# Final RMS normalisation and output store spread over the Vector, GpSimd and Scalar engines, with new completion semaphores for the left and right halves

A Trainium2 kernel in raw Bass, reviewed for correctness before it was run.

## The reference

~~~python
import jax, jax.numpy as jnp
from jax import lax
import numpy as np
D_MODEL = 1024
BATCH = 1
SEQ = 512
DEPTH = 1
EPS = 1e-6
SGU_CHUNK = 128
SGU_GROUPS = 8
SGU_WIDTH = D_MODEL
SGU_GROUP_DIM = SGU_WIDTH // SGU_GROUPS
GLA_HEADS = 4
GLA_DK = D_MODEL // 2
GLA_DV = D_MODEL
GLA_HEAD_DK = GLA_DK // GLA_HEADS
GLA_HEAD_DV = GLA_DV // GLA_HEADS
GLA_LOWRANK = 16
GLA_GATE_NORMALIZER = 16.0
GLA_CHUNK = 64
D_FF = -(-(8 * D_MODEL) // (3 * 256)) * 256
IN_SIZES = (SGU_WIDTH, SGU_WIDTH, GLA_DK, GLA_DK, GLA_DV, GLA_DV, GLA_LOWRANK, D_MODEL, D_MODEL)
IN_COLS = 2 * SGU_WIDTH + 2 * GLA_DK + 2 * GLA_DV + GLA_LOWRANK + 2 * D_MODEL
kernel_name = "hybrid_gmlp_gla_gated_merge"
def rms_norm(x, w):
    xf = x.astype(jnp.float32)
    y = xf * lax.rsqrt(jnp.mean(xf * xf, axis=-1, keepdims=True) + EPS)
    return (y * w.astype(jnp.float32)).astype(x.dtype)
def layer_norm(x, w, b):
    xf = x.astype(jnp.float32)
    mu = jnp.mean(xf, axis=-1, keepdims=True)
    var = jnp.mean(jnp.square(xf - mu), axis=-1, keepdims=True)
    y = (xf - mu) * lax.rsqrt(var + EPS)
    return (y * w.astype(jnp.float32) + b.astype(jnp.float32)).astype(x.dtype)
def chunked_sgu(u, v, ln_w, ln_b, w_s, b_s):
    B, S, _ = v.shape
    n = S // SGU_CHUNK
    v = layer_norm(v, ln_w, ln_b)
    vc = v.reshape(B, n, SGU_CHUNK, SGU_GROUPS, SGU_GROUP_DIM)
    mask = jnp.tril(jnp.ones((SGU_CHUNK, SGU_CHUNK), dtype=bool))
    w = jnp.where(mask[None], w_s, jnp.zeros_like(w_s)).astype(v.dtype)
    mixed = jnp.einsum('gts,bnsgc->bntgc', w, vc) + b_s.T.astype(v.dtype)[:, :, None]
    return u * mixed.reshape(B, S, SGU_WIDTH)
def gla(q, k, v, gk, r, norm_w):
    out_dtype = q.dtype
    B, S, _ = q.shape
    n = S // GLA_CHUNK
    def heads(t, d):
        return t.astype(jnp.float32).reshape(B, n, GLA_CHUNK, GLA_HEADS, d).transpose(0, 3, 1, 2, 4)
    qh = heads(q, GLA_HEAD_DK) * (GLA_HEAD_DK ** -0.5)
    kh = heads(k, GLA_HEAD_DK)
    vh = heads(v, GLA_HEAD_DV)
    g = heads(gk, GLA_HEAD_DK)
    b = jnp.cumsum(g, axis=3)
    b_last = b[:, :, :, -1:, :]
    q_dec = qh * jnp.exp(b)
    k_dec = kh * jnp.exp(-b)
    k_end = kh * jnp.exp(b_last - b)
    mask = jnp.tril(jnp.ones((GLA_CHUNK, GLA_CHUNK), dtype=bool))
    scores = jnp.einsum('bhntd,bhnsd->bhnts', q_dec, k_dec)
    scores = jnp.where(mask, scores, 0.0)
    o_intra = jnp.einsum('bhnts,bhnsv->bhntv', scores, vh)
    kv = jnp.einsum('bhnsd,bhnsv->bhndv', k_end, vh)
    decay = jnp.exp(b_last[:, :, :, 0, :])
    def step(state, inp):
        dec, kv_n = inp
        return dec[..., None] * state + kv_n, state
    s0 = jnp.zeros((B, GLA_HEADS, GLA_HEAD_DK, GLA_HEAD_DV), jnp.float32)
    _, s_prev = lax.scan(step, s0, (jnp.moveaxis(decay, 2, 0), jnp.moveaxis(kv, 2, 0)))
    s_prev = jnp.moveaxis(s_prev, 0, 2)
    o = o_intra + jnp.einsum('bhntd,bhndv->bhntv', q_dec, s_prev)
    o = o * lax.rsqrt(jnp.mean(o * o, axis=-1, keepdims=True) + EPS) * norm_w.astype(jnp.float32)
    o = o.transpose(0, 2, 3, 1, 4).reshape(B, S, GLA_DV)
    return (o * jax.nn.silu(r.astype(jnp.float32))).astype(out_dtype)
def setup_inputs(seed: int = 0) -> dict:
    key = jax.random.key(seed)
    ks = jax.random.split(key, 24)
    L = DEPTH
    nrm = jax.random.normal
    def dense(k, fan_in, fan_out):
        return nrm(k, (L, fan_in, fan_out), jnp.float32) * fan_in ** -0.5
    def gain(k, d):
        return 1.0 + 0.05 * nrm(k, (L, d), jnp.float32)
    return {
        "x": nrm(ks[0], (BATCH, SEQ, D_MODEL), jnp.float32),
        "norm1_w": gain(ks[1], D_MODEL),
        "w_in": dense(ks[2], D_MODEL, IN_COLS),
        "b_in": 0.02 * nrm(ks[3], (L, IN_COLS), jnp.float32),
        "sgu_ln_w": gain(ks[4], SGU_WIDTH),
        "sgu_ln_b": 0.02 * nrm(ks[5], (L, SGU_WIDTH), jnp.float32),
        "sgu_w": 0.5 * SGU_CHUNK ** -0.5 * nrm(ks[6], (L, SGU_GROUPS, SGU_CHUNK, SGU_CHUNK), jnp.float32),
        "sgu_b": 1.0 + 0.1 * nrm(ks[7], (L, SGU_GROUPS, SGU_CHUNK), jnp.float32),
        "w_gk2": dense(ks[8], GLA_LOWRANK, GLA_DK),
        "b_gk": 0.1 * nrm(ks[9], (L, GLA_DK), jnp.float32),
        "gla_norm_w": gain(ks[10], GLA_HEAD_DV),
        "w_branch_a": dense(ks[11], SGU_WIDTH, D_MODEL),
        "w_branch_b": dense(ks[12], GLA_DV, D_MODEL),
        "w_out": dense(ks[13], D_MODEL, D_MODEL),
        "norm2_w": gain(ks[14], D_MODEL),
        "w_ffn_gate": dense(ks[15], D_MODEL, D_FF),
        "w_ffn_up": dense(ks[16], D_MODEL, D_FF),
        "w_ffn_down": dense(ks[17], D_FF, D_MODEL),
        "final_norm_w": 1.0 + 0.05 * nrm(ks[18], (D_MODEL,), jnp.float32),
    }
def reference(x, norm1_w, w_in, b_in, sgu_ln_w, sgu_ln_b, sgu_w, sgu_b, w_gk2, b_gk,
              gla_norm_w, w_branch_a, w_branch_b, w_out, norm2_w, w_ffn_gate, w_ffn_up,
              w_ffn_down, final_norm_w):
    split_points = [int(s) for s in np.cumsum(IN_SIZES)[:-1]]
    h = x
    for l in range(DEPTH):
        xn = rms_norm(h, norm1_w[l])
        proj = xn @ w_in[l] + b_in[l]
        u, v, q, k, vg, r, g_lr, gate_a, gate_b = jnp.split(proj, split_points, axis=-1)
        ya = chunked_sgu(jax.nn.gelu(u), jax.nn.gelu(v), sgu_ln_w[l], sgu_ln_b[l], sgu_w[l], sgu_b[l])
        gk = jax.nn.log_sigmoid((g_lr @ w_gk2[l] + b_gk[l]).astype(jnp.float32)) / GLA_GATE_NORMALIZER
        yb = gla(q, k, vg, gk, r, gla_norm_w[l])
        merged = jax.nn.sigmoid(gate_a) * (ya @ w_branch_a[l]) + jax.nn.sigmoid(gate_b) * (yb @ w_branch_b[l])
        h = h + merged @ w_out[l]
        xn2 = rms_norm(h, norm2_w[l])
        h = h + (jax.nn.silu(xn2 @ w_ffn_gate[l]) * (xn2 @ w_ffn_up[l])) @ w_ffn_down[l]
    return rms_norm(h, final_norm_w)
_drawn_inputs = setup_inputs
def setup_inputs(seed=0):
    import zlib
    import numpy as np
    out = dict(_drawn_inputs(seed))
    spreads = {}
    factors = {'b_in': 3.514,
     'sgu_ln_w': 8.0,
     'sgu_ln_b': 38.011,
     'b_gk': 4.032,
     'gla_norm_w': 3.379,
     'sgu_b': 2.785,
     'norm2_w': 2.834}
    for name, (base, spread) in spreads.items():
        noise = np.random.default_rng([zlib.crc32(name.encode()), seed]).standard_normal(out[name].shape)
        drawn = base * np.exp(spread * noise) if base else spread * noise
        out[name] = __import__('jax').numpy.asarray(drawn.astype(out[name].dtype))
    for name, factor in factors.items():
        out[name] = (out[name] * factor).astype(out[name].dtype)
    return out
~~~

## The kernel before

This version passed the check below.

Parts that the change does not touch are left out, as marked.

~~~python
from contextlib import ExitStack
import numpy as np
import concourse.bass as bass
from concourse import mybir
ALU = mybir.AluOpType
ACT = mybir.ActivationFunctionType
F32 = mybir.dt.float32
F32R = mybir.dt.float32r
BF16 = mybir.dt.bfloat16
U8 = mybir.dt.uint8
P = 128
SEQ = 512
D = 1024
TT = SEQ // P
KD = D // P
HEADS = 4
DK = 128
DV = 256
CHUNK = 64
NCH = SEQ // CHUNK
GROUPS = 8
LOWRANK = 16
DFF = 2816
KF = DFF // P
EPS = 1e-6
GATE_NORM = 16.0
KV_BANKS = (2, 3, 5)
BLK = 2048
HALF = 512
C_U, C_V, C_Q, C_K, C_VG, C_R, C_LR, C_GA, C_GB = 0, 1024, 2048, 2560, 3072, 4096, 5120, 5136, 6160
B_VG = 0
B_QK = 8
B_RU = 12
B_MERGE = 20
B_OUT = 36
B_FFN = 40
FFN_IT = DFF // 256
PAIRS = FFN_IT - 1
HT = SEQ // 2
DOWN_BLKS = KF // 2
B_DOWN = B_FFN + 2
N_BLKS = B_DOWN + DOWN_BLKS
SKIPPED = 2 * PAIRS
K_QK, K_LR, K_R, K_U, K_GA, K_GB, K_BGK, K_GN, K_N1, K_N2, K_END = 0, 8, 9, 17, 25, 33, 41, 45, 47, 55, 63
WARM_UP = 17
KB = 1024
BASE = 16512
def build(nc, x, x_t, wstream, w_lr, cols, vbias, lnw, lnb, sgub, sgu_wt, w_gk2, ident_d, causal_d, finalw, out):
    with ExitStack() as ctx:
        def sb(name, kb, shape, dtype=F32):
            return nc.alloc_sbuf_tensor_at(name, shape, dtype, offset=BASE + int(kb * KB))
        def sem(name):
            return ctx.enter_context(nc.semaphore(name))
# ... lines 54 to 79 left out
        lnw_bc = sb("lnw_bc", 136, [P, D])
        lnb_bc = sb("lnb_bc", 140, [P, D])
        ya = sb("ya", 112, [P, KD, SEQ])
        yb = sb("yb", 128, [P, KD, SEQ])
        mg_hi = sb("mg_hi", 112, [P, KD, SEQ], F32R)
        mg_lo = sb("mg_lo", 128, [P, KD, SEQ], F32R)
        act = sb("act", 112, [P, KF, SEQ])
        qk = sb("qk", 144, [P, 2 * HEADS, SEQ])
        yb_hi = sb("yb_hi", 144, [P, KD, SEQ], F32R)
        yb_lo = sb("yb_lo", 160, [P, KD, SEQ], F32R)
        hx = sb("hx", 140, [P, KD, SEQ])
        tf = [sb(f"tf{n}", 124 + 4 * n, [P, 4, HT]) for n in range(4)]
        tb_hi = [sb(f"tb_hi{n}", 156 + 8 * n, [P, 4, HT], F32R) for n in range(3)]
        tb_lo = [sb(f"tb_lo{n}", 160 + 8 * n, [P, 4, HT], F32R) for n in range(3)]
        wp = [sb(f"wp{c}", 16 * c, [P, 2, KD, 2 * P]) for c in range(2)]
        SLOT = {"A11": 181, "S1": 189, "A22": 189, "S2": 197, "S4": 197, "S3": 32, "A12": 40}
        op_hi = {n: sb(f"{n}_hi", kb, [P, 2, 4, P], F32R) for n, kb in SLOT.items()}
        op_lo = {n: sb(f"{n}_lo", kb + 4, [P, 2, 4, P], F32R) for n, kb in SLOT.items()}
        sq_junk0 = sb("sq_junk0", 190, [P, D])
        sq_junk = sb("sq_junk", 160, [P, D])
        sq_junk2 = sb("sq_junk2", 176, [P, D])
        g = sb("g", 160, [P, HEADS, SEQ])
        cum = sb("cum", 168, [P, NCH, CHUNK])
        rest = sb("rest", 170, [P, NCH, CHUNK])
        expb = sb("expb", 172, [P, NCH, CHUNK])
        ah = [sb(f"ah{s}", 156 + 4 * s, [P, 2, SEQ], F32R) for s in range(2)]
        al = [sb(f"al{s}", 164 + 4 * s, [P, 2, SEQ], F32R) for s in range(2)]
        ken = sb("ken", 176, [P, TT, P])
        osq = sb("osq", 176, [P, SEQ])
        sct = sb("sct", 178, [P, TT, P])
        vst = sb("vst", 180, [P, TT, DV])
        vns = sb("vns", 184, [P, TT, DV])
        state = sb("state", 188, [P, TT - 1, DV])
        kx = sb("kx", 191, [P, TT, CHUNK])
        rs = sb("rs", 195, [P, SEQ])
        lr_raw = sb("lr_raw", 180, [P, KD, P])
        lr_w = sb("lr_w", 184, [P, KD, P], F32R)
        glr = sb("glr", 192, [P, SEQ], F32R)
        gk2_raw = sb("gk2_raw", 188, [P, HEADS * DK])
        gk2 = sb("gk2", 195, [P, HEADS * DK], F32R)
        zabs = sb("zabs", 180, [P, HEADS, SEQ])
        sg_a = sb("sg_a", 176, [P, 2, SEQ])
        sg_b = sb("sg_b", 180, [P, 2, SEQ])
# ... lines 123 to 143 left out
        acc = ctx.enter_context(nc.psum_tensor("acc", [P, 8, HALF], F32))
# ... lines 145 to 174 left out
        cum_ready, rest_ready, exp_ready, decayed = sem("cum_ready"), sem("rest_ready"), sem("exp_ready"), sem("decayed")
        staged, kend_turned, ken_ready = sem("staged"), sem("kend_turned"), sem("ken_ready")
        scores_done, sct_ready, kv_done, state_ready = sem("scores_done"), sem("sct_ready"), sem("kv_done"), sem("state_ready")
        mixed_done, mixed_biased, ya_ready = sem("mixed_done"), sem("mixed_biased"), sem("ya_ready")
        o_done, sq_ready, osq_ready, ms_done, osd_ready, orstd_ready, yb_scaled, yb_ready = (
            sem("o_done"), sem("sq_ready"), sem("osq_ready"), sem("ms_done"), sem("osd_ready"),
            sem("orstd_ready"), sem("yb_scaled"), sem("yb_ready"))
        y_hi_ready = sem("y_hi_ready")
        branch_done, branch_free, prod_ready, msum_ready, mg_hi_ready = (
            sem("branch_done"), sem("branch_free"), sem("prod_ready"), sem("msum_ready"), sem("mg_hi_ready"))
        gate_done, up_done, sil_ready, act_ready = sem("gate_done"), sem("up_done"), sem("sil_ready"), sem("act_ready")
        ah_ready, al_ready = sem("ah_ready"), sem("al_ready")
        k1_landed = [sem(f"k1_landed{c}") for c in range(2)]
        k2_landed = [sem(f"k2_landed{c}") for c in range(2)]
        a21_copied = sem("a21_copied")
        s_formed, op_high, s_low, plain_low = sem("s_formed"), sem("op_high"), sem("s_low"), sem("plain_low")
        t_formed, t_high, t_low = sem("t_formed"), sem("t_high"), sem("t_low")
        product_done, taken, joined = sem("product_done"), sem("taken"), sem("joined")
        silp_ready, pair_ready = sem("silp_ready"), sem("pair_ready")
        first_ms_ready = sem("first_ms_ready")
        h0_low = sem("h0_low")
        y_ready, y_stored = sem("y_ready"), sem("y_stored")
        block = ctx.enter_context(nc.Block())
        def wk(t, s):
            return t[s][:, :].rearrange("p (k n) -> p k n", k=KD)
        def wn(t, s):
            return t[s][:, :].rearrange("p (k n) -> p k n", k=2)
        @block.sync
        def _(sp):
            sp.dma_start(xw[:, 0:2, :], x_t[:, 0:2, :]).then_inc(xt_landed[0], 16)
            sp.dma_start(raw[0][:, 0:D], wstream[0][:, 0:D]).then_inc(first_half_landed, 16)
            sp.dma_start(raw[0][:, D:BLK], wstream[0][:, D:BLK]).then_inc(raw_landed[0], 16)
            sp.dma_start(xw[:, 2:4, :], x_t[:, 2:4, :]).then_inc(xt_landed[1], 16)
            sp.dma_start(raw[1][:, :], wstream[1]).then_inc(raw_landed[1], 16)
            for q in range(2, 4):
                sp.dma_start(xw[:, 2 * q:2 * q + 2, :], x_t[:, 2 * q:2 * q + 2, :]).then_inc(xt_landed[q], 16)
            sp.dma_start(swt[:, :, :], sgu_wt).then_inc(swt_landed, 16)
            for t in range(2):
                sp.dma_start(xn_in[:, t, :], x[t * P:(t + 1) * P, :]).then_inc(x_landed[t], 16)
            sp.wait_ge(block0_low, 1)
            with sp.Fori(1, B_DOWN // 2) as i:
                for s in range(2):
                    sp.wait_ge(hi_ready, i * 2 + (s - 1))
# ... lines 218 to 230 left out
            sp.wait_ge(lo_ready, B_DOWN)
            pair_weights(wstream[B_DOWN:B_DOWN + 2], 0)
            sp.wait_ge(up_done, 2)
            pair_weights(wstream[B_DOWN + 2:B_DOWN + 4], 1)
            with sp.Fori(1, PAIRS // 2) as i:
                for c in range(2):
                    pair_read((i, c - 1))
                    pair_weights(wstream[bass.ds(i * 4 + (B_DOWN + 2 * c), 2)], c)
            pair_read((None, PAIRS - 1))
            for s in range(2):
                sp.dma_start(raw[s][:, :], wstream[B_DOWN + SKIPPED + s]).then_inc(raw_landed[s], 16)
            with sp.Fori(B_DOWN // 2 + 1, N_BLKS // 2) as i:
                for s in range(2):
                    sp.wait_ge(hi_ready, i * 2 + (s - 1))
                    sp.wait_ge(lo_ready, i * 2 + (s - 1))
                    sp.dma_start(raw[s][:, :], wstream[bass.ds(i * 2 + (SKIPPED + s), 1)].rearrange("a p n -> (a p) n")
                                 ).then_inc(raw_landed[s], 16)
            sp.wait_ge(hi_ready, N_BLKS - 2)
            sp.wait_ge(lo_ready, N_BLKS - 2)
            sp.dma_start(raw[0][:, :], wstream[N_BLKS + SKIPPED - 1]).then_inc(raw_landed[0], 16)
            for t in range(TT - 1):
                sp.wait_ge(y_ready, 2 * t + 2)
                sp.dma_start(out[t * P:(t + 1) * P, :], h[:, t, :]).then_inc(y_stored, 16)
            for hf in range(2):
                sp.wait_ge(y_ready, 2 * TT - 1 + hf)
                hs = slice(hf * HALF, (hf + 1) * HALF)
                sp.dma_start(out[(TT - 1) * P:TT * P, hs], h[:, TT - 1, hs]).then_inc(y_stored, 16)
            sp.wait_ge(y_stored, 16 * (TT + 1))
        @block.gpsimd
        def _(pool):
            def low(b, s, landed):
                pool.wait_ge(raw_landed[s], landed)
                pool.wait_ge(hi_ready, b + 1)
                pool.tensor_tensor(w_lo[s][:, :], raw[s][:, :], w_hi[s][:, :], ALU.subtract).then_inc(lo_ready, 1)
            pool.wait_ge(raw_landed[0], 16)
            pool.wait_ge(hi_ready, 1)
            pool.tensor_tensor(w_lo[0][:, D:BLK], raw[0][:, D:BLK], w_hi[0][:, D:BLK], ALU.subtract).then_inc(lo_ready, 1)
            low(1, 1, 16)
            pool.wait_ge(swt_landed, 16)
            pool.affine_select(out=swt[:, :, :], in_=swt[:, :, :], compare_op=ALU.is_ge, fill=0.0, base=0,
                               pattern=[[0, GROUPS], [1, P]], channel_multiplier=-1).then_inc(swt_masked, 1)
            with pool.Fori(1, B_FFN // 2) as i:
                for s in range(2):
                    low(i * 2 + s, s, i * 16 + 16)
            low(B_FFN, 0, 8 * B_FFN + 16)
            for hf in range(2):
                pool.wait_ge(xt_hi_ready, 4 + hf + 1)
                pool.tensor_tensor(xt_lo[:, 4 * hf:4 * hf + 4, 0:P], hx[:, 4 * hf:4 * hf + 4, 0:P],
                                   xt_hi[:, 4 * hf:4 * hf + 4, 0:P], ALU.subtract).then_inc(h0_low, 1)
            low(B_FFN + 1, 1, 8 * B_FFN + 16)
            def plain(name, c, ks, cs, high):
                pool.wait_ge(op_high, high)
                pool.tensor_tensor(op_lo[name][:, :, :, :], wp[c][:, :, ks, cs], op_hi[name][:, :, :, :], ALU.subtract
                                   ).then_inc(plain_low, 1)
# ... lines 285 to 290 left out
            def gated_pair(p):
                pool.wait_ge(silp_ready, at(p, 1))
                pool.tensor_tensor(act[:, bass.ds(at(p, 2), 2), :].rearrange("p a (h t) -> p (a h) t", h=2),
                                   silp[:, :, :], cq[:, :, 1, :], ALU.mult).then_inc(pair_ready, 1)
            def pair(p, c, first=False, last=False):
                a12_low(c, at(p, 7, (5 if first else 4) - 7))
                if not first:
                    gated_pair((p[0], p[1] - 1))
                a22_low(c, at(p, 7, 6 - 7))
                if not last:
                    a11_low(1 - c, at(p, 7, 1))
            a11_low(0, 1)
            pair((None, 1), 0, first=True)
            with pool.Fori(1, PAIRS // 2) as i:
                for c in (1, 0):
                    pair((i, 1 - c), c)
            pair((None, PAIRS), 1, last=True)
            pool.wait_ge(product_done, 7 * PAIRS - 3)
            low(B_DOWN, 0, 8 * B_DOWN + 16)
            gated_pair((None, PAIRS))
            low(B_DOWN + 1, 1, 8 * B_DOWN + 16)
            with pool.Fori(B_DOWN // 2 + 1, N_BLKS // 2) as i:
                for s in range(2):
                    low(i * 2 + s, s, i * 16 + 16)
            low(N_BLKS - 1, 0, 16 * (N_BLKS // 2 + 1))
        @block.scalar
        def _(a):
            a.dma_start(par[:, :], cols).then_inc(par_landed, 16)
            a.dma_start(ident[:, :], ident_d).then_inc(ident_landed, 16)
            def high(b, s, landed):
                a.wait_ge(raw_landed[s], landed)
                a.activation(w_hi[s][:, :], raw[s][:, :], ACT.Copy).then_inc(hi_ready, 1)
            def high2(b, s, used, n):
                a.wait_ge(used, n)
                high(b, s, (b - s) * 8 + 16)
            def stats(src, t, junk, n0):
                a.activation(junk[:, :], src, ACT.Square, accum_out=ms[:, t:t + 1]).then_inc(sq_sum, 1)
                a.wait_ge(sq_sum, n0 + t + 1)
                a.activation(sd[:, t:t + 1], ms[:, t:t + 1], ACT.Sqrt, bias=eps, scale=1.0 / D).then_inc(sd_ready, 1)
            def split_turned(t):
                for hf in range(2):
                    a.wait_ge(turned_w, 2 * t + hf + 1)
                    ks, ts = slice(4 * hf, 4 * hf + 4), slice(t * P, (t + 1) * P)
                    a.activation(xt_hi[:, ks, ts], hx[:, ks, ts], ACT.Copy).then_inc(xt_hi_ready, 1)
            def x_high(q):
                a.wait_ge(weighed, 2 * q + 2)
                a.activation(xw_hi[:, 2 * q:2 * q + 2, :], xw[:, 2 * q:2 * q + 2, :], ACT.Copy).then_inc(xw_hi_ready, 1)
            x_high(0)
            a.wait_ge(first_half_landed, 16)
            a.activation(w_hi[0][:, 0:D], raw[0][:, 0:D], ACT.Copy).then_inc(first_half_hi, 1)
            a.wait_ge(raw_landed[0], 16)
            a.activation(w_hi[0][:, D:BLK], raw[0][:, D:BLK], ACT.Copy).then_inc(hi_ready, 1)
            x_high(1)
            high(1, 1, 16)
# ... lines 345 to 364 left out
            a.wait_ge(row_done, 1)
            a.activation(rms_row[:, :], bank[0][:, :], ACT.Copy).then_inc(row_ready, 1)
            for q in range(4):
                a.wait_ge(xw_scaled, 2 * q + 2)
                a.activation(xt_hi[:, 2 * q:2 * q + 2, :], xw[:, 2 * q:2 * q + 2, :], ACT.Copy).then_inc(xt_hi_ready, 1)
            a.wait_ge(lr_landed, 16)
            a.activation(lr_w[:, :, :], lr_raw[:, :, :], ACT.Copy).then_inc(lr_hi_ready, 1)
            a.wait_ge(gk2_landed, 16)
            a.activation(gk2[:, :], gk2_raw[:, :], ACT.Copy).then_inc(gk2_hi_ready, 1)
            for j in range(3):
                high2(6 + j, j % 2, block_used, 3 + j + 1)
            high2(9, 1, acc_done, 16)
            for t in range(TT):
                a.wait_ge(acc_free, 8 + 8 + 2 * t + 2)
                a.activation(vgs[:, 1, t, :], vgs[:, 1, t, :], ACT.Gelu_apprx_tanh).then_inc(vgelu_ready, 1)
            a.wait_ge(lr_done, 1)
# ... lines 381 to 394 left out
            a.wait_ge(zabs_ready, HEADS)
            a.activation(zabs[:, :, :], zabs[:, :, :], ACT.Exp, scale=-1.0).then_inc(zexp_ready, 1)
            a.wait_ge(zexp_ready, 1)
            a.activation(zabs[:, :, :], zabs[:, :, :], ACT.Ln, bias=1.0).then_inc(zln_ready, 1)
# ... lines 399 to 401 left out
            with a.Fori(0, HEADS) as i:
# ... lines 403 to 407 left out
                a.wait_ge(cum_ready, i + 1)
                a.activation(expb[:, :, :], cum[:, :, :], ACT.Exp, scale=1.0 / GATE_NORM).then_inc(exp_ready, 1)
                a.wait_ge(rest_ready, i + 1)
                a.activation(rest[:, :, :], rest[:, :, :], ACT.Exp, scale=1.0 / GATE_NORM).then_inc(exp_ready, 1)
                a.activation(cum[:, :, :], cum[:, :, :], ACT.Exp, scale=-1.0 / GATE_NORM).then_inc(exp_ready, 1)
                a.wait_ge(vn_ready, 2 * TT)
                a.activation(vst[:, :, :], vgs[:, 0, :, bass.ds(i * DV, DV)], ACT.Copy).then_inc(staged, 1)
                a.activation(vns[:, :, :], vgs[:, 1, :, bass.ds(i * DV, DV)], ACT.Copy).then_inc(staged, 1)
                silu_r(1)
                high2(i * 2 + (B_RU + 2), 0, tile_done, i * 4 + 10)
# ... lines 418 to 420 left out
                a.wait_ge(kend_turned, i + 1)
                a.activation(ken[:, :, :], bank[4][:, :], ACT.Copy).then_inc(ken_ready, 1)
                a.wait_ge(tile_done, i * 4 + 12)
                a.activation(ya[:, bass.ds(i * 2 + 1, 1), :], bank[1][:, :].unsqueeze(1), ACT.Gelu_apprx_tanh,
# ... lines 425 to 434 left out
            for q in range(2):
                a.activation(ya_hi[:, 4 * q:4 * q + 4, :], ya[:, 4 * q:4 * q + 4, :], ACT.Copy).then_inc(y_hi_ready, 1)
            for q in range(2):
                a.wait_ge(yb_ready, 4 * q + 4)
# ... lines 439 to 460 left out
            def normalise_h(t):
                a.wait_ge(rstd_ready, TT + t + 1)
                if t >= 2:
                    a.wait_ge(turned, 2 * (t - 1))
                a.activation(hn[:, t % 2, :], h[:, t, :], ACT.Identity, scale=rstd[:, t:t + 1]).then_inc(norm_ready, 1)
            stats_h(0)
            normalise_h(0)
# ... lines 468 to 478 left out
            def t_split(n, dst):
                a.wait_ge(t_formed, n + 1)
                a.activation(dst, tf[n][:, :, :], ACT.Copy).then_inc(t_high, 1)
            def a21_copy(c, landed):
                a.wait_ge(k1_landed[c], landed)
                a.activation(diff, wp[c][:, :, 0:4, P:2 * P], ACT.Copy).then_inc(a21_copied, 1)
            def plain_high(name, c, ks, cs, landed, n):
                a.wait_ge(landed[c], n)
                a.activation(op_hi[name][:, :, :, :], wp[c][:, :, ks, cs], ACT.Copy).then_inc(op_high, 1)
            def a11_high(c, n):
                plain_high("A11", c, slice(0, 4), slice(0, P), k1_landed, n)
# ... lines 490 to 493 left out
            def s_high(name, src, formed):
                a.wait_ge(s_formed, formed)
                a.activation(op_hi[name][:, :, :, :], src, ACT.Copy).then_inc(op_high, 1)
            def gate(t):
                a.wait_ge(gate_done, t + 1)
# ... lines 499 to 516 left out
            def take_p1(p, first=False):
                a.wait_ge(product_done, at(p, 7, 1 - 7))
                if not first:
                    a.wait_ge(joined, at(p, 5, 1 - 10))
                a.activation(p1[:, :], bank[0][:, :], ACT.Copy).then_inc(taken, 1)
            def take_c11(p, first=False):
                a.wait_ge(product_done, at(p, 7, 5 - 7))
                if not first:
                    a.wait_ge(pair_ready, at(p, 1, -1))
                a.activation(cq[:, 0, :, :], bank[0][:, :].rearrange("p (g t) -> p g t", g=2), ACT.Copy).then_inc(taken, 1)
            def act_high(m, s):
                a.activation(ah[s][:, :, :], act[:, bass.ds(m * 2, 2), :], ACT.Copy).then_inc(ah_ready, 1)
            def pair(p, c, n, nn, first=False, last=False):
                if not first:
# ... lines 531 to 563 left out
            a.wait_ge(pair_ready, PAIRS)
            a.dma_start(fw[:, :], finalw.partition_broadcast(P)).then_inc(fw_landed, 16)
            high2(B_DOWN + 2, 0, block_used, 9 + 1)
            act_high(2, 0)
            with a.Fori(0, 4) as i:
                for s in range(2):
                    high2(i * 2 + (B_DOWN + 3 + s), 1 - s, block_used, i * 2 + (9 + 2 + s))
                    act_high(i * 2 + (3 + s), 1 - s)
            a.activation(warm[1], eps, ACT.Sqrt)
            for t in range(TT):
                a.wait_ge(acc_free, 32 + 2 * t + 1)
                a.activation(sq_junk2[:, 0:HALF], h[:, t, 0:HALF], ACT.Square, accum_out=ms[:, t:t + 1]).then_inc(sq_sum, 1)
                a.wait_ge(sq_sum, 2 * TT + 2 * t + 1)
                a.activation(first_ms[:, t:t + 1], ms[:, t:t + 1], ACT.Identity, bias=eps, scale=1.0 / D
                             ).then_inc(first_ms_ready, 1)
                a.wait_ge(acc_free, 32 + 2 * t + 2)
                a.activation(sq_junk2[:, HALF:D], h[:, t, HALF:D], ACT.Square, accum_out=second_sum[:, t:t + 1]).then_inc(sq_sum, 1)
                a.wait_ge(sq_sum, 2 * TT + 2 * t + 2)
                a.wait_ge(first_ms_ready, t + 1)
                a.activation(sd[:, t:t + 1], second_sum[:, t:t + 1], ACT.Sqrt, bias=first_ms[:, t:t + 1], scale=1.0 / D
                             ).then_inc(sd_ready, 1)
        @block.vector
        def _(v):
            v.memset(eps, EPS).then_inc(eps_set, 1)
            v.memset(keep[:, :], 1.0).then_inc(keep_set, 1)
            v.memset(ones_dv[:, :], 1.0 / DV).then_inc(ones_set, 1)
            v.wait_ge(keep_set, 1)
            v.memset(keep[:, :].rearrange("p (c t) -> p c t", t=CHUNK)[:, :, 0:1], 0.0).then_inc(keep_set, 1)
            v.wait_ge(par_landed, 16)
            def weigh_turned(t):
                for hf in range(2):
                    n = 2 * t + hf
                    v.wait_ge(turned, n + 1)
                    ks = slice(4 * hf, 4 * hf + 4)
                    w = par[:, K_N2 + 4 * hf:K_N2 + 4 * hf + 4].unsqueeze(2).broadcast_to([P, 4, P])
                    v.tensor_tensor(hx[:, ks, t * P:(t + 1) * P], bank[2 * t + hf][:, :].rearrange("p (k t) -> p k t", k=4), w, ALU.mult
                                    ).then_inc(turned_w, 1)
            def low_turned(t):
                for hf in range(2):
                    v.wait_ge(xt_hi_ready, 4 + 2 * t + hf + 1)
                    ks, ts = slice(4 * hf, 4 * hf + 4), slice(t * P, (t + 1) * P)
                    v.tensor_tensor(xt_lo[:, ks, ts], hx[:, ks, ts], xt_hi[:, ks, ts], ALU.subtract).then_inc(xt_ready, 1)
            for q in range(4):
# ... lines 607 to 617 left out
            for t in range(TT):
                v.wait_ge(sd_ready, t + 1)
                v.reciprocal(rstd[:, t:t + 1], sd[:, t:t + 1]).then_inc(rstd_ready, 1)
                v.wait_ge(rstd_ready, t + 1)
                v.tensor_scalar(rms_diag[:, t, :], ident[:, :], rstd[:, t:t + 1], float(DV), ALU.mult, ALU.mult
                                ).then_inc(diag_ready, 1)
            v.wait_ge(vbias_landed, 16)
            def values(i):
                for t in range(TT):
                    for hf in range(2):
                        v.wait_ge(acc_done, i * 8 + (2 * t + hf + 1))
                        cs = slice(hf * HALF, (hf + 1) * HALF)
                        v.scalar_tensor_tensor(vgs[:, i, t, cs], bank[2 * t + hf][:, :], rstd[:, t:t + 1],
                                               vbias_bc[:, i, cs], ALU.mult, ALU.add).then_inc(acc_free, 1)
            values(0)
            v.wait_ge(row_ready, 1)
            for k in range(KD):
                v.tensor_tensor(xw[:, k, :], xw[:, k, :], rms_row[:, :], ALU.mult).then_inc(xw_scaled, 1)
            for q in range(4):
                ks = slice(2 * q, 2 * q + 2)
# ... lines 638 to 654 left out
            v.scalar_tensor_tensor(glr[c1, :], bank[4][c1, :], par[c1, K_LR:K_LR + 1], glr[c1, :],
                                   ALU.add, ALU.subtract).then_inc(glr_ready, 1)
            for t in range(TT):
                v.wait_ge(vgelu_ready, t + 1)
                for hf in range(2):
                    v.bn_stats(bnst[:, t, hf, :], vgs[:, 1, t, hf * HALF:(hf + 1) * HALF]).then_inc(bn_ready, 1)
                v.wait_ge(bn_ready, 2 * t + 2)
                v.bn_aggr(bnag[:, t, :], bnst[:, t, :, :]).then_inc(bnag_ready, 1)
            for hd in range(HEADS):
                v.wait_ge(zabs_ready, hd + 1)
                v.tensor_scalar(g[:, hd, :], bank[4 + hd][:, :], par[:, K_BGK + hd:K_BGK + hd + 1], 0.0,
                                ALU.add, ALU.min).then_inc(zmin_ready, 1)
            v.wait_ge(zln_ready, 1)
            v.wait_ge(zmin_ready, HEADS)
            v.tensor_tensor(g[:, :, :], g[:, :, :], zabs[:, :, :], ALU.subtract).then_inc(g_ready, 1)
            v.wait_ge(vsd_ready, 1)
            v.reciprocal(rstd[:, :], sd[:, :]).then_inc(vrstd_ready, 1)
            v.wait_ge(vrstd_ready, 1)
            v.wait_ge(ln_landed, 32)
            for t in range(TT):
                v.tensor_scalar(vgs[:, 1, t, :], vgs[:, 1, t, :], bnag[:, t, 0:1], rstd[:, t:t + 1],
                                ALU.subtract, ALU.mult).then_inc(vnorm_ready, 1)
            for t in range(TT):
                v.wait_ge(vnorm_ready, t + 1)
                v.tensor_tensor(vgs[:, 1, t, :], vgs[:, 1, t, :], lnw_bc[:, :], ALU.mult).then_inc(vscaled, 1)
            for t in range(TT):
                v.wait_ge(vscaled, t + 1)
                v.tensor_tensor(vgs[:, 1, t, :], vgs[:, 1, t, :], lnb_bc[:, :], ALU.add).then_inc(vn_ready, 2)
            v.wait_ge(g_ready, 1)
            v.wait_ge(keep_set, 2)
# ... lines 685 to 687 left out
            with v.Fori(0, HEADS) as i:
                v.tensor_tensor_scan(cum[:, :, :].rearrange("p c t -> p (c t)"), keep[:, :],
                                     g[:, bass.ds(i, 1), :].rearrange("p a t -> p (a t)"), 0.0,
                                     ALU.mult, ALU.add).then_inc(cum_ready, 1)
                v.wait_ge(cum_ready, i + 1)
                v.tensor_tensor(rest[:, :, :], cum[:, :, CHUNK - 1:CHUNK].broadcast_to([P, NCH, CHUNK]), cum[:, :, :],
# ... lines 694 to 698 left out
                ends = decay.rearrange("p (t c) -> p t c", c=2)
                v.tensor_tensor(pair_decay[:, :].unsqueeze(2), ends[:, :, 0:1], ends[:, :, 1:2], ALU.mult).then_inc(decayed, 1)
                v.scalar_tensor_tensor(expb[:, :, :].rearrange("p c t -> p (c t)"),
                                       qk[:, bass.ds(i, 1), :].rearrange("p a t -> p (a t)"), DK ** -0.5,
                                       expb[:, :, :].rearrange("p c t -> p (c t)"), ALU.mult, ALU.mult).then_inc(decayed, 1)
                v.wait_ge(exp_ready, i * 3 + 2)
                kh = qk[:, bass.ds(i + HEADS, 1), :].rearrange("p a (c t) -> p (a c) t", t=CHUNK)
# ... lines 706 to 783 left out
            def rstd_h(t):
                v.wait_ge(sd_ready, TT + t + 1)
                v.reciprocal(rstd[:, t:t + 1], sd[:, t:t + 1]).then_inc(rstd_ready, 1)
            residual(0, 16)
            rstd_h(0)
# ... lines 789 to 806 left out
            def form_s1(c, landed, copied):
                v.wait_ge(a21_copied, copied)
                v.wait_ge(k2_landed[c], landed)
                v.tensor_tensor(chain, diff, wp[c][:, :, 4:8, P:2 * P], ALU.add).then_inc(s_formed, 1)
            def form_s3(c):
                v.tensor_tensor(diff, wp[c][:, :, 0:4, 0:P], diff, ALU.subtract).then_inc(s_formed, 1)
# ... lines 813 to 828 left out
            def first_gated(t):
                v.wait_ge(sil_ready, t + 1)
                v.wait_ge(up_done, t + 1)
                v.tensor_tensor(act[:, t, :], bank[2 + t][:, :], sil[:, t, :], ALU.mult).then_inc(act_ready, 1)
            v.tensor_tensor(tf[2][:, :, :], b22, b12, ALU.subtract).then_inc(t_formed, 1)
            t_low_of(1, tb_lo[1][:, :, :], tb_hi[1][:, :, :])
# ... lines 835 to 845 left out
            def join_u2(p):
                v.wait_ge(product_done, at(p, 7, 3 - 7))
                v.wait_ge(taken, at(p, 2, -1))
                v.tensor_tensor(u2[:, :], bank[1][:, :], p1[:, :], ALU.add).then_inc(joined, 1)
            def join_u3(p):
                v.wait_ge(product_done, at(p, 7, 4 - 7))
                v.wait_ge(joined, at(p, 5, 1 - 5))
                v.tensor_tensor(u3[:, :], bank[3][:, :], u2[:, :], ALU.add).then_inc(joined, 1)
            def quarter(n, b, u):
                return v.tensor_tensor(cq[:, n, :, :], bank[b][:, :].rearrange("p (g t) -> p g t", g=2),
# ... lines 856 to 886 left out
                join_c22(p, first)
                if last:
                    act_low(1, 1)
                if not last:
                    form_s3(1 - c)
                join_c21(p)
                if not last:
                    s_low_of("S1", chain, at(p, 7, 2))
                    s_low_of("S3", diff, at(p, 7, 3))
                    v.wait_ge(s_low, at(p, 4, 1))
            pair((None, 1), 0, 16, first=True)
            with v.Fori(1, PAIRS // 2) as i:
                pair((i, 0), 1, i * 16 + 16)
                pair((i, 1), 0, i * 16 + 16)
            pair((None, PAIRS), 1, 0, last=True)
            join_c12((None, PAIRS))
            act_low(2, 0)
            with v.Fori(0, 4) as i:
                for s in range(2):
                    act_low(i * 2 + (3 + s), 1 - s)
            v.wait_ge(fw_landed, 16)
            def finish(t):
                v.wait_ge(sd_ready, 2 * TT + t + 1)
                v.reciprocal(rstd[:, t:t + 1], sd[:, t:t + 1]).then_inc(rstd_ready, 1)
                v.wait_ge(rstd_ready, 2 * TT + t + 1)
                for hf in range(2):
                    hs = slice(hf * HALF, (hf + 1) * HALF)
                    v.scalar_tensor_tensor(h[:, t, hs], h[:, t, hs], rstd[:, t:t + 1], fw[:, hs], ALU.mult, ALU.mult
                                           ).then_inc(y_ready, 1)
            residual(0, 24)
            finish(0)
            residual(1, 24)
            residual(2, 24)
            finish(1)
            residual(3, 24)
            finish(2)
            finish(3)
        @block.tensor
        def _(pe):
            def turn(src, dst0, t):
                pe.wait_ge(norm_ready, t + 1)
                for hf in range(2):
                    for k in range(4):
                        c = (4 * hf + k) * P
                        last = pe.transpose(bank[dst0 + hf][:, k * P:(k + 1) * P], src[:, c:c + P], ident[:, :])
                    last.then_inc(turned, 1)
            def arrived(b):
                pe.wait_ge(hi_ready, b + 1)
                pe.wait_ge(lo_ready, b + 1)
            def tile_T(dst, wh, wl, t, rh, rl, ts=slice(0, SEQ)):
                cs = slice(t * P, (t + 1) * P)
                for k in range(KD):
                    pe.matmul(dst, wh[:, k, cs], rh[:, k, ts], start=(k == 0), stop=False)
                    pe.matmul(dst, wh[:, k, cs], rl[:, k, ts], start=False, stop=False)
                    last = pe.matmul(dst, wl[:, k, cs], rh[:, k, ts], start=False, stop=(k == KD - 1))
                return last
            def block_N(s, lh, ll, first, last, before=None, between=None, order=range(TT)):
                wh, wl = wn(w_hi, s), wn(w_lo, s)
                for t in order:
                    if before is not None:
                        before(t)
                    for hf in range(2):
# ... lines 949 to 955 left out
                        if last:
                            mm.then_inc(acc_done, 1)
                        if between is not None and hf == 0:
                            between(t)
# ... lines 960 to 981 left out
            for b in range(1, B_QK):
# ... lines 983 to 986 left out
                if b == 4:
                    pe.wait_ge(diag_ready, TT)
                    pe.wait_ge(acc_free, 8 + 1)
                    for t in range(TT):
                        mm = pe.matmul(bank[0][:, t * P:(t + 1) * P], ones_dv[:, :], rms_diag[:, t, :], start=True, stop=True)
                    mm.then_inc(row_done, 1)
                def free(t):
                    if b == 4:
                        pe.wait_ge(acc_free, 8 + 2 * t + 2)
                        if t == 0:
                            pe.wait_ge(row_ready, 1)
# ... lines 998 to 1002 left out
            pe.wait_ge(ident_landed, 16)
            pe.wait_ge(acc_free, 8 + 8 + 5)
            for k in range(KD):
                pe.matmul(bank[4][:, :], lr_w[:, k, :], xt_hi[:, k, :], start=(k == 0), stop=False)
                mm = pe.matmul(bank[4][:, :], lr_w[:, k, :], xt_lo[:, k, :], start=False, stop=(k == KD - 1))
            mm.then_inc(lr_done, 1)
            def queries_or_keys(i):
                for j in range(2):
                    arrived(i * 2 + (B_QK + j))
                    for t in range(2):
                        n = 2 * j + t
                        pe.wait_ge(tile_free, i * 4 + (n + 1))
                        tile_T(bank[n][:, :], wk(w_hi, j), wk(w_lo, j), t, xt_hi, xt_lo).then_inc(tile_done, 1)
            pe.wait_ge(acc_free, 8 + 16)
            pe.sem_inc(tile_free, 4)
            queries_or_keys(0)
# ... lines 1019 to 1211 left out
def kernel(x, norm1_w, w_in, b_in, sgu_ln_w, sgu_ln_b, sgu_w, sgu_b, w_gk2, b_gk, gla_norm_w,
# ... lines 1213 to 1253 left out
    aps = {k: nc.dram_tensor(k, a.shape, mybir.dt.from_np(a.dtype), kind="ExternalInput").ap() for k, a in arrays.items()}
    aps["out"] = nc.dram_tensor("out", (SEQ, D), F32, kind="ExternalOutput").ap()
# ... lines 1256 to 1259 left out
~~~

## The change

The tail of the kernel, the last residual add followed by the final RMS norm, was mostly serial work on the Vector engine. The change splits each token tile into a left and a right half. GpSimd weighs and scales the right halves of tiles 0 and 1, GpSimd and the Scalar engine together finish the left half of tile 3, and the Vector engine keeps the rest. The semaphores `left_ready` and `right_ready` replace `y_ready`, so that the Sync engine can store a tile once both halves are done.

~~~diff
--- before.py
+++ after.py
@@ -97,8 +97,9 @@
         op_lo = {n: sb(f"{n}_lo", kb + 4, [P, 2, 4, P], F32R) for n, kb in SLOT.items()}
         sq_junk0 = sb("sq_junk0", 190, [P, D])
         sq_junk = sb("sq_junk", 160, [P, D])
         sq_junk2 = sb("sq_junk2", 176, [P, D])
+        weighed_h = sb("weighed_h", 181, [P, 3, HALF])
         g = sb("g", 160, [P, HEADS, SEQ])
         cum = sb("cum", 168, [P, NCH, CHUNK])
         rest = sb("rest", 170, [P, NCH, CHUNK])
         expb = sb("expb", 172, [P, NCH, CHUNK])
@@ -192,9 +193,10 @@
         product_done, taken, joined = sem("product_done"), sem("taken"), sem("joined")
         silp_ready, pair_ready = sem("silp_ready"), sem("pair_ready")
         first_ms_ready = sem("first_ms_ready")
         h0_low = sem("h0_low")
-        y_ready, y_stored = sem("y_ready"), sem("y_stored")
+        left_ready, right_ready, y_stored = sem("left_ready"), sem("right_ready"), sem("y_stored")
+        right_weighed, last_weighed = sem("right_weighed"), sem("last_weighed")
         block = ctx.enter_context(nc.Block())
         def wk(t, s):
             return t[s][:, :].rearrange("p (k n) -> p k n", k=KD)
         def wn(t, s):
@@ -248,12 +250,13 @@
             sp.wait_ge(hi_ready, N_BLKS - 2)
             sp.wait_ge(lo_ready, N_BLKS - 2)
             sp.dma_start(raw[0][:, :], wstream[N_BLKS + SKIPPED - 1]).then_inc(raw_landed[0], 16)
             for t in range(TT - 1):
-                sp.wait_ge(y_ready, 2 * t + 2)
+                sp.wait_ge(left_ready, t + 1)
+                sp.wait_ge(right_ready, t + 1)
                 sp.dma_start(out[t * P:(t + 1) * P, :], h[:, t, :]).then_inc(y_stored, 16)
-            for hf in range(2):
-                sp.wait_ge(y_ready, 2 * TT - 1 + hf)
+            for hf, ready in enumerate((left_ready, right_ready)):
+                sp.wait_ge(ready, TT)
                 hs = slice(hf * HALF, (hf + 1) * HALF)
                 sp.dma_start(out[(TT - 1) * P:TT * P, hs], h[:, TT - 1, hs]).then_inc(y_stored, 16)
             sp.wait_ge(y_stored, 16 * (TT + 1))
         @block.gpsimd
@@ -312,8 +315,17 @@
             with pool.Fori(B_DOWN // 2 + 1, N_BLKS // 2) as i:
                 for s in range(2):
                     low(i * 2 + s, s, i * 16 + 16)
             low(N_BLKS - 1, 0, 16 * (N_BLKS // 2 + 1))
+            pool.wait_ge(fw_landed, 16)
+            for t in range(2):
+                pool.wait_ge(acc_free, 32 + 2 * t + 2)
+                pool.tensor_tensor(weighed_h[:, t, :], h[:, t, HALF:D], fw[:, HALF:D], ALU.mult).then_inc(right_weighed, 1)
+                pool.wait_ge(rstd_ready, 2 * TT + t + 1)
+                pool.wait_ge(right_weighed, t + 1)
+                pool.tensor_scalar(h[:, t, HALF:D], weighed_h[:, t, :], rstd[:, t:t + 1], None, ALU.mult).then_inc(right_ready, 1)
+            pool.wait_ge(acc_free, 32 + 7)
+            pool.tensor_tensor(weighed_h[:, 2, :], h[:, 3, 0:HALF], fw[:, 0:HALF], ALU.mult).then_inc(last_weighed, 1)
         @block.scalar
         def _(a):
             a.dma_start(par[:, :], cols).then_inc(par_landed, 16)
             a.dma_start(ident[:, :], ident_d).then_inc(ident_landed, 16)
@@ -581,8 +593,11 @@
                 a.wait_ge(sq_sum, 2 * TT + 2 * t + 2)
                 a.wait_ge(first_ms_ready, t + 1)
                 a.activation(sd[:, t:t + 1], second_sum[:, t:t + 1], ACT.Sqrt, bias=first_ms[:, t:t + 1], scale=1.0 / D
                              ).then_inc(sd_ready, 1)
+            a.wait_ge(last_weighed, 1)
+            a.wait_ge(rstd_ready, 3 * TT)
+            a.activation(h[:, 3, 0:HALF], weighed_h[:, 2, :], ACT.Copy, scale=rstd[:, 3:4]).then_inc(left_ready, 1)
         @block.vector
         def _(v):
             v.memset(eps, EPS).then_inc(eps_set, 1)
             v.memset(keep[:, :], 1.0).then_inc(keep_set, 1)
@@ -904,24 +919,34 @@
             with v.Fori(0, 4) as i:
                 for s in range(2):
                     act_low(i * 2 + (3 + s), 1 - s)
             v.wait_ge(fw_landed, 16)
-            def finish(t):
+            def add_half(t, hf):
+                v.wait_ge(acc_done, 24 + 2 * t + hf + 1)
+                hs = h[:, t, hf * HALF:(hf + 1) * HALF]
+                v.tensor_tensor(hs, bank[2 * t + hf][:, :], hs, ALU.add).then_inc(acc_free, 1)
+            def root(t):
                 v.wait_ge(sd_ready, 2 * TT + t + 1)
                 v.reciprocal(rstd[:, t:t + 1], sd[:, t:t + 1]).then_inc(rstd_ready, 1)
+            def scale_half(t, hf, ready):
                 v.wait_ge(rstd_ready, 2 * TT + t + 1)
-                for hf in range(2):
-                    hs = slice(hf * HALF, (hf + 1) * HALF)
-                    v.scalar_tensor_tensor(h[:, t, hs], h[:, t, hs], rstd[:, t:t + 1], fw[:, hs], ALU.mult, ALU.mult
-                                           ).then_inc(y_ready, 1)
-            residual(0, 24)
-            finish(0)
-            residual(1, 24)
-            residual(2, 24)
-            finish(1)
-            residual(3, 24)
-            finish(2)
-            finish(3)
+                hs = slice(hf * HALF, (hf + 1) * HALF)
+                v.scalar_tensor_tensor(h[:, t, hs], h[:, t, hs], rstd[:, t:t + 1], fw[:, hs], ALU.mult, ALU.mult
+                                       ).then_inc(ready, 1)
+            add_half(0, 0)
+            add_half(0, 1)
+            for t in range(2):
+                add_half(t + 1, 0)
+                root(t)
+                scale_half(t, 0, left_ready)
+                add_half(t + 1, 1)
+            add_half(3, 0)
+            root(2)
+            add_half(3, 1)
+            scale_half(2, 0, left_ready)
+            scale_half(2, 1, right_ready)
+            root(3)
+            scale_half(3, 1, right_ready)
         @block.tensor
         def _(pe):
             def turn(src, dst0, t):
                 pe.wait_ge(norm_ready, t + 1)
~~~

## The check

The check is the build for the chip, then a run in the instruction-level simulator with its race detector on. The run must end, and the outputs must be finite and agree with the reference within bounds. The ways it can end:

A. it passes
B. a data race: two accesses to the same memory (SBUF, PSUM or DRAM) that nothing orders, a PSUM bank conflict among them
C. a semaphore race: a wait that different increments can meet, or an increment or clear that is not ordered with a wait and can change what the wait sees
D. deadlock or hang: instructions wait on each other for ever, whether the build finds the cycle, the simulator stops, or the run times out
E. NaN or inf turns up in an output or on the way
F. wrong values: finite, but they differ from the reference by more than the check allows
G. a read of memory that was never written or still holds another tile's data, or an access out of bounds
H. the build refuses the kernel: no space, an operand or instruction that the hardware rules do not allow, or a check of the builder such as low-precision accumulation
I. the chip stops the program with an error

## The review, before the run

**Completion semaphores (highest risk).** `sp` stores tile t after `sp.wait_ge(left_ready, t + 1)` and `sp.wait_ge(right_ready, t + 1)`. A count identifies a tile only if the increments come in tile order.

`left_ready` gets three increments from Vector (tiles 0, 1, 2) and one from Scalar (tile 3). Scalar first waits on `rstd_ready, 3 * TT`, which is 12. `root(3)` supplies that, and Vector issues it after `scale_half(2, 0, left_ready)`. The order 0, 1, 2, 3 is therefore forced.

`right_ready` gets two increments from GpSimd (tiles 0, 1) and two from Vector (tiles 2, 3). For the counts to name tiles, Vector's `scale_half(2, 1, right_ready)` must follow GpSimd's tile 1 increment.

- In this tail Vector waits on `acc_done` (PE), `sd_ready` (Scalar), its own `rstd_ready`, and `fw_landed`.
- Scalar's statistics wait on `acc_free`, `sq_sum` and `first_ms_ready`, none of them from GpSimd's new work.
- PE depends on GpSimd only through earlier work, such as the weight splits.

No chain leads from GpSimd's `tensor_scalar(h[:, 1, HALF:D], ...)` to Vector's third-tile increment. The wait `right_ready >= 2` can be met by GpSimd tile 0 plus Vector tile 2. The DMA would then read `h[:, 1, HALF:D]` while GpSimd still has to write it. The waits for 1 and 3 are ambiguous in the same way. Only the final wait for 4 is sound, since it needs every increment.

In likely timing GpSimd wins. Its tile 1 work follows `acc_free` 36 by roughly 2 µs, while Vector's `scale_half(2, 1)` must follow `add_half(3, 1)`, four PE-paced halves later. The values would probably be correct in a run, but that is timing and not order. The ambiguous wait is what a race detector should report.

**`acc_free` counts.** Vector increments in the order (0,0)=33, (0,1)=34, (1,0)=35, (1,1)=36, (2,0)=37, (2,1)=38, (3,0)=39, (3,1)=40. GpSimd waits for 34, 36 and 39, and Scalar for 32+2t+1 and 32+2t+2. All of these match.

**Deadlock.** `root(0)` needs Scalar statistics at 34, `root(1)` at 36, `root(2)` at 38 and `root(3)` at 40. Each count is reached before its `root`. `last_weighed` needs only 39. No cycle found.

**In-place writes to `h`.** Every scaling write waits for `rstd_ready` of its tile. That follows `sd_ready`, which follows both Square reads. GpSimd's own read and write are joined by `right_weighed`. Scalar's write to `h[:, 3, 0:HALF]` follows GpSimd's read through `last_weighed`. Safe.

**`weighed_h`.** It is 6 KB at 181 to 187, clear of `sq_junk2` (176 to 180). It reuses the A11 operand slots (181 to 189). GpSimd's first write waits for `acc_free` 34, hence `acc_done` 26, hence the completion of PE's earlier product matmuls. The placement of `fw` is not shown; an overlap there is a small remaining risk.

**`rstd` and `fw`.** Each `rstd` column is written once in this phase and read after its count. GpSimd and Vector both wait for `fw_landed`.

**PSUM.** `add_half` waits `24 + 2t + hf + 1` on `acc_done` and reads `bank[2t + hf]`, the tile-to-bank mapping that `values` uses. GpSimd touches SBUF only.

**Output DMAs.** There are three full tiles and two halves, so 16 × 5 matches `16 * (TT + 1)`.

**Operands.** `pool.tensor_scalar` with a per-partition scalar and no second operation looks ordinary. So does `ACT.Copy` with a `[P, 1]` scale, although earlier code used `Identity` for that. A small build risk remains.

**Numerics.** Only the multiplication order changes, (h·fw)·rstd against (h·rstd)·fw, which is a rounding difference.

**Least trusted place:** `right_ready`, shared by GpSimd and Vector with nothing ordering their increments.

A 14%, B 9%, C 70%, D 1%, E 0.5%, F 1%, G 0.5%, H 3.5%, I 0.5%.

Forecast: C

## The result

The version failed with a semaphore race.

~~~text
SemaphoreRace: DVE (I-1893) increments semaphore 230:right_ready from 2 to 3 and is not ordered after SP (I-294)'s wait for it >= 1, which can be met by Pool (I-460) (incremented it to 1) and also by this update: on hardware the wait may pass after either.
~~~

## The repair

A later version passed the same check. Against the failing version:

~~~diff
--- before.py
+++ after.py
@@ -188,19 +188,20 @@
         k1_landed = [sem(f"k1_landed{c}") for c in range(2)]
         k2_landed = [sem(f"k2_landed{c}") for c in range(2)]
         a21_copied = sem("a21_copied")
         s_formed, op_high, s_low, plain_low = sem("s_formed"), sem("op_high"), sem("s_low"), sem("plain_low")
         t_formed, t_high, t_low = sem("t_formed"), sem("t_high"), sem("t_low")
         product_done, taken, joined = sem("product_done"), sem("taken"), sem("joined")
         silp_ready, pair_ready = sem("silp_ready"), sem("pair_ready")
         first_ms_ready = sem("first_ms_ready")
         h0_low = sem("h0_low")
-        left_ready, right_ready, y_stored = sem("left_ready"), sem("right_ready"), sem("y_stored")
+        vector_scaled, pool_scaled, scalar_scaled, y_stored = (
+            sem("vector_scaled"), sem("pool_scaled"), sem("scalar_scaled"), sem("y_stored"))
         right_weighed, last_weighed = sem("right_weighed"), sem("last_weighed")
         block = ctx.enter_context(nc.Block())
         def wk(t, s):
             return t[s][:, :].rearrange("p (k n) -> p k n", k=KD)
         def wn(t, s):
             return t[s][:, :].rearrange("p (k n) -> p k n", k=2)
         @block.sync
         def _(sp):
             sp.dma_start(xw[:, 0:2, :], x_t[:, 0:2, :]).then_inc(xt_landed[0], 16)
@@ -245,23 +246,26 @@
                 for s in range(2):
                     sp.wait_ge(hi_ready, i * 2 + (s - 1))
                     sp.wait_ge(lo_ready, i * 2 + (s - 1))
                     sp.dma_start(raw[s][:, :], wstream[bass.ds(i * 2 + (SKIPPED + s), 1)].rearrange("a p n -> (a p) n")
                                  ).then_inc(raw_landed[s], 16)
             sp.wait_ge(hi_ready, N_BLKS - 2)
             sp.wait_ge(lo_ready, N_BLKS - 2)
             sp.dma_start(raw[0][:, :], wstream[N_BLKS + SKIPPED - 1]).then_inc(raw_landed[0], 16)
             for t in range(TT - 1):
-                sp.wait_ge(left_ready, t + 1)
-                sp.wait_ge(right_ready, t + 1)
+                sp.wait_ge(vector_scaled, t + 1 if t < 2 else 4)
+                sp.wait_ge(pool_scaled, min(t + 1, 2))
                 sp.dma_start(out[t * P:(t + 1) * P, :], h[:, t, :]).then_inc(y_stored, 16)
-            for hf, ready in enumerate((left_ready, right_ready)):
-                sp.wait_ge(ready, TT)
+            for hf in range(2):
+                if hf == 0:
+                    sp.wait_ge(scalar_scaled, 1)
+                else:
+                    sp.wait_ge(vector_scaled, 5)
                 hs = slice(hf * HALF, (hf + 1) * HALF)
                 sp.dma_start(out[(TT - 1) * P:TT * P, hs], h[:, TT - 1, hs]).then_inc(y_stored, 16)
             sp.wait_ge(y_stored, 16 * (TT + 1))
         @block.gpsimd
         def _(pool):
             def low(b, s, landed):
                 pool.wait_ge(raw_landed[s], landed)
                 pool.wait_ge(hi_ready, b + 1)
                 pool.tensor_tensor(w_lo[s][:, :], raw[s][:, :], w_hi[s][:, :], ALU.subtract).then_inc(lo_ready, 1)
@@ -316,19 +320,19 @@
                 for s in range(2):
                     low(i * 2 + s, s, i * 16 + 16)
             low(N_BLKS - 1, 0, 16 * (N_BLKS // 2 + 1))
             pool.wait_ge(fw_landed, 16)
             for t in range(2):
                 pool.wait_ge(acc_free, 32 + 2 * t + 2)
                 pool.tensor_tensor(weighed_h[:, t, :], h[:, t, HALF:D], fw[:, HALF:D], ALU.mult).then_inc(right_weighed, 1)
                 pool.wait_ge(rstd_ready, 2 * TT + t + 1)
                 pool.wait_ge(right_weighed, t + 1)
-                pool.tensor_scalar(h[:, t, HALF:D], weighed_h[:, t, :], rstd[:, t:t + 1], None, ALU.mult).then_inc(right_ready, 1)
+                pool.tensor_scalar(h[:, t, HALF:D], weighed_h[:, t, :], rstd[:, t:t + 1], None, ALU.mult).then_inc(pool_scaled, 1)
             pool.wait_ge(acc_free, 32 + 7)
             pool.tensor_tensor(weighed_h[:, 2, :], h[:, 3, 0:HALF], fw[:, 0:HALF], ALU.mult).then_inc(last_weighed, 1)
         @block.scalar
         def _(a):
             a.dma_start(par[:, :], cols).then_inc(par_landed, 16)
             a.dma_start(ident[:, :], ident_d).then_inc(ident_landed, 16)
             def high(b, s, landed):
                 a.wait_ge(raw_landed[s], landed)
                 a.activation(w_hi[s][:, :], raw[s][:, :], ACT.Copy).then_inc(hi_ready, 1)
@@ -590,19 +594,19 @@
                              ).then_inc(first_ms_ready, 1)
                 a.wait_ge(acc_free, 32 + 2 * t + 2)
                 a.activation(sq_junk2[:, HALF:D], h[:, t, HALF:D], ACT.Square, accum_out=second_sum[:, t:t + 1]).then_inc(sq_sum, 1)
                 a.wait_ge(sq_sum, 2 * TT + 2 * t + 2)
                 a.wait_ge(first_ms_ready, t + 1)
                 a.activation(sd[:, t:t + 1], second_sum[:, t:t + 1], ACT.Sqrt, bias=first_ms[:, t:t + 1], scale=1.0 / D
                              ).then_inc(sd_ready, 1)
             a.wait_ge(last_weighed, 1)
             a.wait_ge(rstd_ready, 3 * TT)
-            a.activation(h[:, 3, 0:HALF], weighed_h[:, 2, :], ACT.Copy, scale=rstd[:, 3:4]).then_inc(left_ready, 1)
+            a.activation(h[:, 3, 0:HALF], weighed_h[:, 2, :], ACT.Copy, scale=rstd[:, 3:4]).then_inc(scalar_scaled, 1)
         @block.vector
         def _(v):
             v.memset(eps, EPS).then_inc(eps_set, 1)
             v.memset(keep[:, :], 1.0).then_inc(keep_set, 1)
             v.memset(ones_dv[:, :], 1.0 / DV).then_inc(ones_set, 1)
             v.wait_ge(keep_set, 1)
             v.memset(keep[:, :].rearrange("p (c t) -> p c t", t=CHUNK)[:, :, 0:1], 0.0).then_inc(keep_set, 1)
             v.wait_ge(par_landed, 16)
             def weigh_turned(t):
@@ -921,37 +925,37 @@
                     act_low(i * 2 + (3 + s), 1 - s)
             v.wait_ge(fw_landed, 16)
             def add_half(t, hf):
                 v.wait_ge(acc_done, 24 + 2 * t + hf + 1)
                 hs = h[:, t, hf * HALF:(hf + 1) * HALF]
                 v.tensor_tensor(hs, bank[2 * t + hf][:, :], hs, ALU.add).then_inc(acc_free, 1)
             def root(t):
                 v.wait_ge(sd_ready, 2 * TT + t + 1)
                 v.reciprocal(rstd[:, t:t + 1], sd[:, t:t + 1]).then_inc(rstd_ready, 1)
-            def scale_half(t, hf, ready):
+            def scale_half(t, hf):
                 v.wait_ge(rstd_ready, 2 * TT + t + 1)
                 hs = slice(hf * HALF, (hf + 1) * HALF)
                 v.scalar_tensor_tensor(h[:, t, hs], h[:, t, hs], rstd[:, t:t + 1], fw[:, hs], ALU.mult, ALU.mult
-                                       ).then_inc(ready, 1)
+                                       ).then_inc(vector_scaled, 1)
             add_half(0, 0)
             add_half(0, 1)
             for t in range(2):
                 add_half(t + 1, 0)
                 root(t)
-                scale_half(t, 0, left_ready)
+                scale_half(t, 0)
                 add_half(t + 1, 1)
             add_half(3, 0)
             root(2)
             add_half(3, 1)
-            scale_half(2, 0, left_ready)
-            scale_half(2, 1, right_ready)
+            scale_half(2, 0)
+            scale_half(2, 1)
             root(3)
-            scale_half(3, 1, right_ready)
+            scale_half(3, 1)
         @block.tensor
         def _(pe):
             def turn(src, dst0, t):
                 pe.wait_ge(norm_ready, t + 1)
                 for hf in range(2):
                     for k in range(4):
                         c = (4 * hf + k) * P
                         last = pe.transpose(bank[dst0 + hf][:, k * P:(k + 1) * P], src[:, c:c + P], ident[:, :])
                     last.then_inc(turned, 1)
~~~

## Why

**The fault.** `right_ready` is one counter with two writers. GpSimd increments it for tiles 0 and 1, with `pool.tensor_scalar(h[:, t, HALF:D], ...).then_inc(right_ready, 1)`. Vector increments it for tiles 2 and 3, through `scale_half(2, 1, right_ready)` and `scale_half(3, 1, right_ready)`. Sync reads the total as a tile number: `sp.wait_ge(right_ready, t + 1)`. That holds only if both GpSimd increments come before Vector's first.

Nothing shown enforces that order:

- Vector's first increment follows, in its own program, all eight `add_half` calls and `root(0)` to `root(2)`. On the way Vector waits on `acc_done`, `sd_ready` and `rstd_ready`.
- `sd_ready` comes from Scalar, whose statistics need Vector's `acc_free` but none of GpSimd's tail.
- GpSimd's tail waits on `fw_landed`, `acc_free`, `rstd_ready` and its own `right_weighed`. Vector waits for nothing that the tail produces before its third-tile increment.

**How the message arises.** The message has GpSimd incrementing the counter to 1. It does not say which engine made it 2; the likely reading is GpSimd again, so that the step "from 2 to 3" is Vector's first increment, for tile 2. Sync's wait for 1 is the `t = 0` pass of the unrolled Python loop.

The message names GpSimd's increment to 1 as one that can meet that wait. Vector's increment is ordered neither after that wait nor after GpSimd's first increment, so it could have met the wait instead. Sync would then store tile 0 although nothing shows that `h[:, 0, HALF:D]` has been scaled. The wait for 2 has the same hole: GpSimd's tile 0 plus Vector's tile 2 satisfies it without tile 1.

**The repair.** The cure is one counter per writing engine, with waits counted on that engine's own order.

- `pool_scaled` is written by GpSimd alone and reaches 1 and 2 for tiles 0 and 1. Sync waits for 1, 2 and 2, from `min(t + 1, 2)`.
- `vector_scaled` is written by Vector alone. (0,0) gives 1, (1,0) gives 2, (2,0) gives 3, (2,1) gives 4 and (3,1) gives 5. Sync waits for 1 and 2, then 4 for all of tile 2, and 5 for the right half of tile 3.
- `scalar_scaled` is written once and waited for once.

Each store now requires the increments of the engines that wrote its data. The ambiguity is removed, not hidden from the checker. The arithmetic and the order of the compute instructions are unchanged. The new signature of `scale_half` only follows the change of counters.

**What is not settled.** Moving Scalar off the shared left counter is not tied to the message. On `left_ready`, Scalar's increment waits for `rstd_ready` 12, which `root(3)` supplies after `scale_half(2, 0, left_ready)`. By counting, the order there was already forced. Splitting only `right_ready` into a GpSimd and a Vector counter might therefore have been enough (not run). The report names one conflict; no run shows which others the checker would have raised.

## On a chip

It could do harm on a chip: if GpSimd fell far enough behind Vector, Sync's wait could pass on Vector's increment, and the DMA could store a right half of tile 0 or 1 that GpSimd had not finished scaling. This rests on the code and on the tool's words "on hardware the wait may pass after either", together with the Trainium skill's "Trainium Architecture — The Big Picture", which says that engines run in parallel and synchronise only through semaphores. No run shows wrong output, and Vector would have to get well ahead for it to happen.

## The review in hindsight

The review named the cause and chose the right letter. The deciding step was to ask whether Vector's first `right_ready` increment must follow GpSimd's second, and to list every wait on the way: "No chain leads from GpSimd's `tensor_scalar(h[:, 1, HALF:D], ...)` to Vector's third-tile increment." It also kept likely timing apart from order, and cleared `left_ready` by tracing `rstd_ready` 12 back to `root(3)`.

Two details are loose. "The waits for 1 and 3 are ambiguous in the same way" is right for 1, the wait the tool reported, but needs a qualification for 3. Different increments can meet that wait too, yet its data is not at risk: GpSimd contributes at most 2, so a count of 3 always includes Vector's tile 2 increment, and that store's right half is ready however the count is reached. And "roughly 2 µs" is an estimate that no run shown supports.

## What to carry to other kernels

When work is spread over several engines and their completions go into one counter, write down which engine makes each increment and look for a chain of waits that forces that order; a likely timing is not such a chain. Without the chain, a wait for n may say no more than that n increments arrived, not which data is ready. Give each producing engine its own semaphore, and derive the consumer's wait values from that engine's program order, as the repair that passed does for compute instructions. This does not carry over to DMAs: the Trainium skill's "DMA: Bandwidth & Descriptors" says that DMAs issued by one engine need not complete in issue order, and asks for one semaphore per transfer in flight.
